# A change to a kernel

A Trainium2 kernel in raw Bass. Each change is traced through the code before it is run; then its result is given, and at the end why.

## The inputs

From the reference program:

~~~python
D_MODEL = 1024
BATCH = 1
SEQ = 1024
DEPTH = 2
DEC_BATCH = 1
DEC_SEQ = 32
PAST_LEN = 256
CHUNK = 64
HEAD_DIM = 64
SWA_HEADS = 8
SWA_KV_HEADS = 2
SWA_GROUP = SWA_HEADS // SWA_KV_HEADS
WINDOW = 128
WIN_CHUNKS = WINDOW // CHUNK
FOX_HEADS = 8
FOX_QBLK = 128
D_FF = 4 * D_MODEL
ROPE_THETA = 10000.0
EPS = 1e-6
SCALE = HEAD_DIM ** -0.5
W_QS = SWA_HEADS * HEAD_DIM
W_KS = SWA_KV_HEADS * HEAD_DIM
W_QF = FOX_HEADS * HEAD_DIM
SPLITS = tuple(np.cumsum([W_QS, W_KS, W_KS, W_QF, W_QF, W_QF]).tolist())
N_IN = SPLITS[-1] + FOX_HEADS
MIX_WIDTH = W_QS + W_QF
kernel_name = "hymba_swa_sink_fox_stream_step"
_drawn_inputs = setup_inputs
def setup_inputs(seed: int = 0) -> dict:
    key = jax.random.key(seed)
    ks = jax.random.split(key, 24)
    f32 = jnp.float32
    keep = min(WINDOW, PAST_LEN)
    nrm = lambda k, shape, s=1.0: (jax.random.normal(k, shape, f32) * s).astype(f32)
    return {
        "x_prompt": nrm(ks[0], (BATCH, SEQ, D_MODEL)),
        "x_sample": nrm(ks[1], (DEC_BATCH, DEC_SEQ, D_MODEL)),
        "c_prompt": nrm(ks[2], (BATCH, D_MODEL)),
        "c_sample": nrm(ks[3], (DEC_BATCH, D_MODEL)),
        "cache_swa_k": nrm(ks[4], (DEPTH, DEC_BATCH, keep, SWA_KV_HEADS, HEAD_DIM)),
        "cache_swa_v": nrm(ks[5], (DEPTH, DEC_BATCH, keep, SWA_KV_HEADS, HEAD_DIM)),
        "cache_fox_k": nrm(ks[6], (DEPTH, DEC_BATCH, PAST_LEN, FOX_HEADS, HEAD_DIM)),
        "cache_fox_v": nrm(ks[7], (DEPTH, DEC_BATCH, PAST_LEN, FOX_HEADS, HEAD_DIM)),
        "cache_fox_logf": jax.nn.log_sigmoid(nrm(ks[8], (DEPTH, DEC_BATCH, PAST_LEN, FOX_HEADS)) + 2.0),
        "w_in": nrm(ks[9], (DEPTH, D_MODEL, N_IN), D_MODEL ** -0.5),
        "b_forget": 2.0 + nrm(ks[10], (DEPTH, FOX_HEADS), 0.5),
        "sinks": nrm(ks[11], (DEPTH, SWA_HEADS), 0.5),
        "w_out": nrm(ks[12], (DEPTH, MIX_WIDTH, D_MODEL), MIX_WIDTH ** -0.5),
        "w_up": nrm(ks[13], (DEPTH, D_MODEL, D_FF), D_MODEL ** -0.5),
        "w_down": nrm(ks[14], (DEPTH, D_FF, D_MODEL), D_FF ** -0.5),
        "w_ada": nrm(ks[15], (DEPTH, D_MODEL, 6 * D_MODEL), D_MODEL ** -0.5),
        "b_ada": nrm(ks[16], (DEPTH, 6 * D_MODEL), 0.01),
        "g_pre_mix": 1.0 + nrm(ks[17], (DEPTH, D_MODEL), 0.05),
        "g_post_mix": 1.0 + nrm(ks[18], (DEPTH, D_MODEL), 0.05),
        "g_pre_mlp": 1.0 + nrm(ks[19], (DEPTH, D_MODEL), 0.05),
        "g_post_mlp": 1.0 + nrm(ks[20], (DEPTH, D_MODEL), 0.05),
    }
def setup_inputs(seed=0):
    import zlib
    import numpy as np
    out = dict(_drawn_inputs(seed))
    spreads = {}
    factors = {'sinks': 8.0, 'b_ada': 2.828}
    for name, (base, spread) in spreads.items():
        noise = np.random.default_rng([zlib.crc32(name.encode()), seed]).standard_normal(out[name].shape)
        drawn = base * np.exp(spread * noise) if base else spread * noise
        out[name] = __import__('jax').numpy.asarray(drawn.astype(out[name].dtype))
    for name, factor in factors.items():
        out[name] = (out[name] * factor).astype(out[name].dtype)
    return out
~~~

## The kernel

This version passes the check below. Parts that the changes do not touch are left out, as marked.

~~~python
from contextlib import ExitStack
import numpy as np
import concourse.bass as bass
from concourse import mybir
ALU = mybir.AluOpType
ACT = mybir.ActivationFunctionType
AX = mybir.AxisListType
F32 = mybir.dt.float32
F32R = mybir.dt.float32r
BF16 = mybir.dt.bfloat16
P = 128
D = 1024
KT = D // P
SEQ, NEW = 1024, 32
TOK = SEQ + NEW
NCH = 3
CH = TOK // NCH
TT = SEQ // P
TAIL = TOK - P
NEWP = P - NEW
DEPTH = 2
HD = 64
NH_S, NKV, NH_F = 8, 2, 8
# ... lines 24 to 32 left out
N_ADA = 6 * D // 256
N_ADA1 = 2 * D // 256
ADA_SLOT = [0, 1, 2, 4, 3, 5, 0, 1]
# ... lines 36 to 40 left out
SLOTW = KT * 264
FOX_ORDER = [6, 7, 4, 5, 2, 3, 0, 1]
NPRE1, NPOST1, NPRE2, NPOST2 = range(4)
# ... lines 44 to 49 left out
def build(nc, a):
    ctx = ExitStack()
    with ctx:
        base = 16512
        def at(name, shape, dt, off):
            return nc.alloc_sbuf_tensor_at(name, shape, dt, offset=base + off)
        def sem(name):
            return ctx.enter_context(nc.semaphore(name))
        FM = KT * TOK * 4
# ... lines 59 to 64 left out
        xr = at("xr", [P, KT, TOK], F32, FM)
# ... lines 66 to 68 left out
        mt = o + 2 * FM
# ... lines 70 to 82 left out
        sz = dz + 6 * SLOTW * 4
# ... lines 84 to 102 left out
        k1 = [at("k1a", [P, SEQ], F32R, o + 20480), at("k1b", [P, SEQ], F32R, dz + 8192)]
# ... lines 104 to 114 stand in the diff
        apt = at("apt", [P, 3, P], F32, o + 17792)
        fs = at("fs", [NH_F, PAST + NEW], F32, o + 19328)
        fsn = at("fsn", [NH_F, PAST + NEW], F32, o + 20480)
        ada_w = [at(f"ada_w{i}", [P, 2048], F32, dz + i * SLOTW * 4) for i in range(6)]
        ada_v = [at(f"ada_v{i}", [P, 2048], F32, 6 * TOK * 4 + i * FM) for i in range(2)]
        cz = sz + 8192
# ... lines 121 to 127 left out
        ident = small("ident", [P, P], F32)
# ... lines 129 to 135 left out
        vt = small("vt", [P, 80], F32)
        mod = small("mod", [P, 48, 2], F32)
        coef = small("coef", [P, 4, KT, 2], F32)
        sc = small("sc", [P, 2, KT], F32)
# ... lines 140 to 150 left out
        qs_new = small("qs_new", [P, 4, NEW], F32)
        ks_new = small("ks_new", [P, NEW], F32)
        vs_new = small("vs_new", [P, P], F32)
        st = small("st", [P, 4, 20], F32)
# ... lines 155 to 162 stand in the diff
        fd = nc.dram_tensor("f_rows", [NH_F, 2, SEQ], F32, kind="Internal").ap()
        S = {}
        def sm(name):
            if name not in S:
                S[name] = sem(name)
            return S[name]
        def wait_apart(e, held, *waits):
            values = [e.to_reg(v) for _, v in waits]
            e.wait_ge(sm(held[0]), held[1])
# ... lines 172 to 178 stand in the diff
            sm(f"x_saved{i}")
        PJ = [("t", u, i) for u in range(N_TM) for i in range(TT + 1)] + \
             [("f", b, j, c) for b in range(N_FM) for j in range(2) for c in range(NCH)]
# ... lines 182 to 209 left out
        def _(sp):
            for n_, t in enumerate((ident, onesd, tri)):
                sp.dma_start(t[:, :], a["consts"][:, n_ * P:(n_ + 1) * P]).then_inc(sm("const_in"), 16)
# ... lines 213 to 224 stand in the diff
            with sp.Fori(0, DEPTH) as l:
# ... lines 226 to 235 left out
                for n_, c_ in (("s_swa_k", "cache_swa_k"), ("s_swa_v", "cache_swa_v")):
                    sp.dma_start(a[n_][l1, 0:WIN - NEW, :], a[c_][l1, NEW:WIN, :]).then_inc(sm("cache_copied"), 16)
                wait_apart(sp, ("cb_ok", 1), ("w_lo", l * NW))
                for b in range(N_ADA1):
                    slot = ADA_SLOT[b]
                    if b == 2:
                        wait_apart(sp, ("cb_ok", 1), ("w_used", l * NW))
                    if b >= 6:
                        wait_apart(sp, ("cb_ok", 1), ("ada_mm", l * N_ADA + b - 5))
                    sp.dma_start(ada_w[slot][:, :].rearrange("p (k n) -> p k n", k=KT),
                                 a["w_ada"][l1, :, b * 256:(b + 1) * 256].rearrange("l (k p) n -> p (l k) n", p=P)).then_inc(sm(f"ada_in{slot}"), 16)
                for c in range(NCH):
                    sp.wait_ge(sm("x_ready"), l * 6 + 1 + c)
                    sp.dma_start(xd[:, :, c * CH:(c + 1) * CH], xr[:, :, c * CH:(c + 1) * CH]).then_inc(sm(f"x_saved{c}"), 16)
                sp.wait_ge(sm("ada_mm"), l * N_ADA + N_ADA1)
                for n in range(N_TM + N_FM):
                    c0, w = TM_COLS[n] if n < N_TM else ((C_QF, 256), (C_QF + 256, 256), (C_KF, 256), (C_KF + 256, 256))[n - N_TM]
                    load_w(l, n, a["w_in"][l1, :, c0:c0 + w].rearrange("l (k p) n -> p (l k) n", p=P))
                    if n == 1:
# ... lines 255 to 258 left out
                        sp.dma_start(a["s_swa_k"][l1, WIN - NEW:WIN, :].rearrange("l p n -> (l p) n"), ro[TT % 2][NEWP:P, 0:P]).then_inc(sm("out_ks"), 16)
                        sp.dma_start(a["s_swa_v"][l1, WIN - NEW:WIN, :].rearrange("l p n -> (l p) n"), vs[NEWP:P, TT, :]).then_inc(sm("out_v"), 16)
                sp.wait_ge(sm("ev_act"), l * n_act(NPJ) + n_act(45))
                sp.dma_start(a["p_fox_v"][l1, :, :].rearrange("l (i p) n -> p (l i) n", p=P), vf[:, 0:TT, :]).then_inc(sm("out_v"), 16)
                sp.dma_start(a["s_fox_v"][l1, :, :].rearrange("l p n -> (l p) n"), vf[NEWP:P, TT, :]).then_inc(sm("out_v"), 16)
                sp.wait_ge(sm("logf_ok"), l + 1)
                sp.dma_start(a["p_fox_logf"][l1, :, :].rearrange("l (i p) n -> p (l i) n", p=P), logf[:, 0:TT, :]).then_inc(sm("out_small"), 16)
                sp.dma_start(a["s_fox_logf"][l1, :, :].rearrange("l p n -> (l p) n"), logf[NEWP:P, TT, :]).then_inc(sm("out_small"), 16)
                def load_ada(b):
                    sp.dma_start(ada_v[b % 2][:, :].rearrange("p (k n) -> p k n", k=KT),
                                 a["w_ada"][l1, :, (N_ADA1 + b) * 256:(N_ADA1 + b + 1) * 256].rearrange("l (k p) n -> p (l k) n", p=P)
                                 ).then_inc(sm(f"ada_v_in{b % 2}"), 16)
# ... lines 271 to 273 left out
                for i in range(TT + 1):
                    sp.wait_ge(sm("ko_ev"), l * (TT + 1) + i + 1)
                    if i < TT:
                        sp.dma_start(a["p_fox_k"][l1, i * P:(i + 1) * P, :].rearrange("l p n -> (l p) n"), ko[i % 2][:, :]).then_inc(sm(f"ko_out{i % 2}"), 16)
                    else:
                        sp.dma_start(a["s_fox_k"][l1, :, :].rearrange("l p n -> (l p) n"), ko[i % 2][NEWP:P, :]).then_inc(sm(f"ko_out{i % 2}"), 16)
                sp.wait_ge(sm("f_lo"), 2 * (l + 1))
                sp.dma_start(fd, frow[:, :, :].bitcast(F32)).then_inc(sm("f_kept"), 16)
                for b in range(2, 16):
                    wait_apart(sp, ("cb_ok", 1), ("ada_mm", l * N_ADA + N_ADA1 + b - 1))
                    load_ada(b)
                wait_apart(sp, ("const_in", 64), ("f_kept", (l + 1) * 16), ("fz_ok", 5 * (l + 1)))
                def load_rows(t, h):
                    row = fd[bass.ds(t * 2 + h, 1), :, :].rearrange("h s n -> (h s) n")
                    sp.dma_start(k2[h][64:66, :].bitcast(F32), row).then_inc(sm(f"frow_in{h}"), 16)
                    sp.dma_start(q2[h][66:68, :].bitcast(F32), row).then_inc(sm(f"frow_in{h}"), 16)
                load_rows(0, 0)
                load_rows(0, 1)
                with sp.Fori(1, 4) as t:
# ... lines 293 to 299 stand in the diff
                for d in range(2):
                    sp.dma_start(cks[:, :, d, :], a["cache_swa_k"][l1, :, :].rearrange("l p (g e) -> (l p) g e", g=NKV)).then_inc(sm("cache_in"), 16)
                sp.dma_start(cvs[:, :], a["cache_swa_v"][l1, :, :].rearrange("l p n -> (l p) n")).then_inc(sm("cache_in"), 16)
# ... lines 303 to 306 left out
                for c in range(NCH):
# ... lines 308 to 319 left out
                for c in range(NCH):
                    sp.wait_ge(sm("x_ready"), l * 6 + 4 + c)
                    sp.dma_start(xd[:, :, c * CH:(c + 1) * CH], xr[:, :, c * CH:(c + 1) * CH]).then_inc(sm(f"x_saved{c}"), 16)
# ... lines 323 to 330 left out
                for c in range(NCH):
# ... lines 332 to 344 stand in the diff
            sp.wait_ge(sm("out_ks"), 16 * DEPTH * 2)
            sp.wait_ge(sm("out_small"), 16 * DEPTH * 2)
            sp.wait_ge(sm("cache_copied"), 16 * DEPTH * 2)
            for c in range(NCH):
# ... lines 349 to 351 left out
        def _(pool):
            pool.memset(zerob[:, :], 0.0).then_inc(sm("zero_ok"), 1)
            pool.memset(epst[:, :], EPS).then_inc(sm("eps_ok"), 1)
            with pool.Fori(0, DEPTH) as l:
# ... lines 356 to 367 left out
                wait_apart(pool, ("zero_ok", 1), ("x_ready", l * 6 + 6))
                pool.memset(y[:, :, :], 0.0).then_inc(sm("y_zero"), 1)
        @block.scalar
        def _(act):
            def copy(out, in_, **kw):
                return act.activation(out, in_, ACT.Copy, **kw)
# ... lines 374 to 376 left out
            for i in range(TT + 1):
                for hf in range(2):
                    q = 2 * i + hf
# ... lines 380 to 386 stand in the diff
                if wb is None:
                    act.wait_ge(sm("w_used"), l * NW + max(0, n - 1))
                    act.wait_ge(sm(f"raw_in{n % 2}"), (l * USES[n % 2] + slot_uses(n) + 1) * 16)
                else:
                    cnt, used = wb
                    act.wait_ge(sm("w_used"), used)
                    act.wait_ge(sm(f"raw_in{n % 2}"), cnt)
                copy(wh[n % 2][:, 0:w], raw[n % 2][:, 0:w]).then_inc(sm("w_hi"), 1)
# ... lines 395 to 406 left out
            def pre_sq(l, nu, c):
                cs = slice(c * CH, (c + 1) * CH)
                act.wait_ge(sm("x_ready"), l * 6 + 1 + (3 if nu == NPRE2 else 0) + c)
                act.activation(sq[:, :, cs], xr[:, :, cs], ACT.Square).then_inc(sm("sq_ok"), 1)
            def pre_hi(l, nu, c):
                cs = slice(c * CH, (c + 1) * CH)
                act.wait_ge(sm("h_full"), l * 6 + (3 if nu == NPRE2 else 0) + c + 1)
                copy(hh[:, :, cs], th[:, :, cs]).then_inc(sm("h_hi"), 1)
# ... lines 415 to 418 left out
                act.activation(sq[:, :, cs], y[:, :, cs], ACT.Square).then_inc(sm("sq_ok"), 1)
# ... lines 420 to 425 stand in the diff
                pre_hi(l, NPRE1, 0)
                act.wait_ge(sm("ada_mm"), l * N_ADA + N_ADA1)
                split_hi(l, 0)
                norm_rb(l, NPRE1, 2)
                pre_hi(l, NPRE1, 1)
                split_hi(l, 1)
                pre_hi(l, NPRE1, 2)
                nr = 0
                for q, it in enumerate(PJ):
                    if it[0] == "t":
                        _, u, i = it
                        b = q % 4
                        if by_act(it):
# ... lines 439 to 443 left out
                            if u == 0:
                                copy(vs[:, i, :], ps[:, b, P:256]).then_inc(sm("ev_act"), 1)
                            else:
                                copy(vf[:, i, (u - 3) * 256:(u - 2) * 256], ps[:, b, 0:256]).then_inc(sm("ev_act"), 1)
                        if u < 3:
# ... lines 449 to 454 left out
                            copy(dst, src).then_inc(sm("rtr_ev"), 1)
# ... lines 456 to 458 left out
                    else:
# ... lines 460 to 462 left out
                        copy(dst[:, 2 * (blk % 2) + j, c * CH:(c + 1) * CH], ps[:, q % 4, 0:CH]).then_inc(sm("ev_act"), 1)
# ... lines 464 to 488 left out
                def k_hi(g):
                    r = slice(64 * g, 64 * g + 64)
                    copy(sk1[g][0:64, :], ks[r, 0:SEQ]).then_inc(sm("sk_hi"), 1)
                    copy(sk1[g][64:128, :], ks[r, 0:SEQ]).then_inc(sm("sk_hi"), 1)
                def v_hi(g):
# ... lines 494 to 497 left out
                    copy(dst, src).then_inc(sm("sv_hi"), 1)
                def q_hi(w):
# ... lines 500 to 502 left out
                    for d in range(2):
                        r = slice(64 * d, 64 * d + 64)
                        copy(sq1[w % 2][r, d:4:2, :], qs[r, 2 * g:2 * g + 2, i * P:(i + 1) * P], scale=SCALE).then_inc(sm("sq_hi"), 1)
# ... lines 506 to 520 left out
                def pt_hi(w):
# ... lines 522 to 525 left out
                    copy(spth[w % 2][:, 0:nk, :, :],
                         ps[:, 4:4 + nk, :].rearrange("p k (h n) -> p k h n", h=4)).then_inc(sm("st_hi"), 1)
# ... lines 528 to 533 stand in the diff
                k_hi(0)
                q_hi(0)
# ... lines 536 to 553 left out
                def stack_hi(t, h, part, first=False):
                    pr = l * 4 + t
                    r = slice(64 * h, 64 * h + 64)
                    t1 = bass.ds(t, 1)
                    act.wait_ge(sm("fs_mm"), pr * 16 if h or first else pr * 16 - 8)
                    if part == 0:
                        src = qf[r, t1, 0:SEQ].rearrange("p t n -> p (t n)")
                        copy(q1[h][r, :], src, scale=SCALE).then_inc(sm("fq_hi"), 1)
                        copy(q2[h][0:64, :], src, scale=SCALE).then_inc(sm("fq_hi"), 1)
                    else:
                        src = kf[r, t1, 0:SEQ].rearrange("p t n -> p (t n)")
                        copy(k1[h][0:64, :], src).then_inc(sm("fq_hi"), 1)
                        copy(k1[h][64:128, :], src).then_inc(sm("fq_hi"), 1)
# ... lines 567 to 577 left out
                def o_hi(t, b):
                    act.wait_ge(sm("pv_mm"), (l * 4 + t) * 8 + (6, 8)[b])
# ... lines 580 to 582 left out
                def fox_pair(t, first, last):
                    pr = act.snap(l * 4 + t)
                    def pt_hi(e):
                        i = FOX_ORDER[e % 8]
                        jb = (e // 2) % 2
                        act.wait_ge(sm("pv_mm"), pr * 8 + (max(0, e // 2 - 1) if first else e // 2 - 1))
                        for bb in range(NBT[e]):
# ... lines 590 to 592 left out
                            copy(pth[jb][:, k0:k1_, (i % 2) * P:(i % 2 + 1) * P],
                                 ps[:, 4 + g % 2, 0:(k1_ - k0) * P].rearrange("p (k n) -> p k n", n=P)).then_inc(sm("ft_hi"), 1)
                    for e in range(16):
                        if e < 15:
                            expo(t, e + 1)
# ... lines 598 to 605 stand in the diff
                            vsrc = vf[:, 0:TT, bass.ds(t * P, P)].rearrange("p t (a n) -> p t a n", n=64)
                            copy(vdst, vsrc).then_inc(sm("fv_hi"), 1)
                            if not first:
                                o_hi(t - 1, 1)
                        if e in (8, 9) and not last:
                            stack_hi(t + 1, 0, e - 8)
                        if e == 13:
                            o_hi(t, 0)
                stack_hi(0, 0, 0, True)
# ... lines 615 to 631 left out
                copy(fsn[:, :], ps[0:NH_F, 3, 0:PAST + NEW], scale=-1.0).then_inc(sm("ck_ev"), 1)
                copy(aqs[:, 0:4, :], qs_new[:, :, :], scale=SCALE).then_inc(sm("aq_ok"), 1)
                copy(aqs[:, 4:8, :], qf[:, :, SEQ:TOK], scale=SCALE).then_inc(sm("aq_ok"), 1)
                for w in range(4):
# ... lines 636 to 649 left out
                    if w % 2:
                        act.wait_ge(sm("ao_mm"), l * 4 + w + 1)
                        t0 = 0 if w < 2 else 4
# ... lines 653 to 680 left out
                def mlp_step(m, last):
# ... lines 682 to 686 left out
                    def u_hi(q):
# ... lines 688 to 691 left out
                        copy(uh[:, q // 3, c * CH:(c + 1) * CH], u_t[q % 2][:, :]).then_inc(sm("u_hi"), 1)
# ... lines 693 to 713 left out
                with act.Fori(0, MSTEPS - 1) as m:
# ... lines 715 to 726 stand in the diff
            dve.tensor_copy(cb[:, 0:P], ident[:, :])
            dve.tensor_copy(cb[:, P:4 * P], cload[:, :]).then_inc(sm("cb_ok"), 1)
            dve.wait_ge(sm("silu_a"), 1)
            dve.tensor_scalar(sct[:, 1, :], sct[:, 0, :], 1.0, None, ALU.add).then_inc(sm("silu_b"), 1)
# ... lines 731 to 733 left out
            dve.tensor_tensor(sc[:, :, :].rearrange("p s k -> p (s k)"), ps[:, 7, 0:16], sct[:, 2, :], ALU.mult).then_inc(sm("silu_b"), 1)
# ... lines 735 to 738 left out
            def pre_scale(l, nu, c):
# ... lines 740 to 745 left out
                dve.tensor_tensor(th[:, :, cs], xr[:, :, cs], rb[(nu * 3 + c) % 2][:, None, :].broadcast_to([P, KT, CH]), ALU.mult).then_inc(sm("nt_ok"), 1)
# ... lines 747 to 757 left out
            def post_norm(l, nu, c):
# ... lines 759 to 763 left out
                dve.tensor_tensor(y[:, :, cs], y[:, :, cs], rb[(nu * 3 + c) % 2][:, None, :].broadcast_to([P, KT, CH]), ALU.mult).then_inc(sm("nt_ok"), 1)
# ... lines 765 to 770 left out
                ins.then_inc(sm("x_ready"), 1)
            def coefs(which):
                for n_ in which:
                    m0, add = ((8, 1.0), (16, 0.0), (32, 1.0), (40, 0.0))[n_]
                    ins = dve.scalar_tensor_tensor(out=coef[:, n_, :, :], in0=mod[:, m0:m0 + KT, :], scalar=add,
                                                   in1=vt[:, 48 + 8 * n_:56 + 8 * n_][:, :, None].broadcast_to([P, KT, 2]), op0=ALU.add, op1=ALU.mult)
                ins.then_inc(sm("coef_ok"), 1)
            with dve.Fori(0, DEPTH) as l:
                dve.wait_ge(sm("v_tr"), l + 1)
                dve.tensor_copy(vt[:, :], ps[:, 7, 0:80]).then_inc(sm("vt_ok"), 1)
# ... lines 781 to 784 left out
                dve.wait_ge(sm("lcache_in"), (l + 1) * 16)
# ... lines 786 to 795 stand in the diff
                pre_scale(l, NPRE1, 1)
                pre_lo(l, NPRE1, 0)
                split_lo(l, 0)
                pre_scale(l, NPRE1, 2)
                pre_lo(l, NPRE1, 1)
                split_lo(l, 1)
                pre_lo(l, NPRE1, 2)
                nr = 0
                for q, it in enumerate(PJ):
# ... lines 805 to 811 left out
                    if u < 3:
# ... lines 813 to 832 left out
                        dve.tensor_tensor(dst[:, :, 1, :], t1[:, :, 1, :], t2[:, :, 1, :], ALU.add).then_inc(sm("rope_ok"), 1)
# ... lines 834 to 875 left out
                def row_max(w):
# ... lines 877 to 886 left out
                    dve.tensor_tensor(s4[:, 12:16], s4[:, 4:8], snk[:, 4 * g:4 * g + 4], ALU.add).then_inc(sm("s_smx"), 1)
                def normalize(w):
# ... lines 889 to 892 left out
                    dve.tensor_tensor(s4[:, 16:20], s4[:, 8:12], s4[:, 12:16], ALU.add).then_inc(sm("s_den"), 1)
# ... lines 894 to 897 left out
                    dve.tensor_tensor(pv, pv, s4[:, 16:20][:, :, None].broadcast_to([P, 4, W]), ALU.mult).then_inc(sm("s_norm"), 1)
# ... lines 899 to 902 left out
                                      spth[w % 2][:, 0:nk, :, :].rearrange("p k h n -> p k (h n)").bitcast(F32), ALU.subtract).then_inc(sm("st_lo"), 1)
# ... lines 904 to 912 stand in the diff
                k_lo(0)
                q_lo(0)
                q_lo(1)
                for w in range(-1, 18):
# ... lines 917 to 928 left out
                    if w == 0:
# ... lines 930 to 937 stand in the diff
                    t1 = bass.ds(t, 1)
                    dve.wait_ge(sm("fq_hi"), pr * 8 + 4 * h + 2 * part + 2)
                    if part == 0:
                        dve.scalar_tensor_tensor(out=q1[h][ro_, :], in0=qf[r, t1, 0:SEQ].rearrange("p t n -> p (t n)"), scalar=SCALE,
                                                 in1=q1[h][r, :].bitcast(F32), op0=ALU.mult, op1=ALU.subtract).then_inc(sm("fq_lo"), 1)
                    else:
                        dve.tensor_tensor(k2[h][0:64, :], kf[r, t1, 0:SEQ].rearrange("p t n -> p (t n)"), k1[h][r, :].bitcast(F32),
                                          ALU.subtract).then_inc(sm("fq_lo"), 1)
                def row_max(t, e):
# ... lines 947 to 950 left out
                    dve.wait_ge(sm("fs_mm"), pr * 16 + e + 1)
# ... lines 952 to 978 left out
                def fox_pair(t, first, last):
                    for e in range(16):
# ... lines 981 to 988 left out
                        if e < 15:
# ... lines 990 to 997 stand in the diff
                            dve.tensor_tensor(half(fvl), vf[:, 0:TT, bass.ds(t * P, P)].rearrange("p t (a n) -> p t a n", n=64),
# ... lines 999 to 1001 left out
                        if e in (9, 10) and not last:
                            stack_lo(t + 1, 0, e - 9)
                        if e == 13:
                            o_lo(t, 0)
                stack_lo(0, 0, 0)
# ... lines 1007 to 1012 stand in the diff
                fox_pair(3, False, True)
                pt_lo(3, 15)
                o_lo(3, 1)
                for w in range(4):
                    W = WIN + NEW if w < 2 else PAST + NEW
                    s4 = st[:, w, :]
                    dve.wait_ge(sm("a_mm"), l * 4 + w + 1)
                    if w < 2:
# ... lines 1021 to 1024 left out
                        dve.tensor_tensor(s4[:, 3:4], s4[:, 1:2], ssnk[:, 0, w:w + 1], ALU.add).then_inc(sm("a_smx"), 1)
                        dve.wait_ge(sm("a_es"), l * 2 + w + 1)
                        dve.wait_ge(sm("a_exp"), l * 4 + w + 1)
                        dve.tensor_tensor(s4[:, 4:5], s4[:, 2:3], s4[:, 3:4], ALU.add).then_inc(sm("a_den"), 1)
# ... lines 1029 to 1038 left out
                    if w % 2:
                        t0 = 0 if w < 2 else 4
                        dve.wait_ge(sm("ao_hi"), 2 * l + w // 2 + 1)
                        dve.tensor_tensor(hl[:, t0:t0 + 4, SEQ:TOK], ps[:, 3, 0:P].rearrange("p (t n) -> p t n", t=4),
                                          hh[:, t0:t0 + 4, SEQ:TOK].bitcast(F32), ALU.subtract).then_inc(sm("ao_lo"), 1)
# ... lines 1044 to 1056 left out
                def mlp_step(m, last):
# ... lines 1058 to 1077 left out
                    for q in range(24):
# ... lines 1079 to 1085 left out
                        dve.tensor_tensor(y[:, kt, cs], ps[:, DB[last][q], 0:CH], y[:, kt, cs], ALU.add).then_inc(sm("d_add"), 1)
                        if last and q == 20:
                            post_norm(l, NPOST2, 0)
                with dve.Fori(0, MSTEPS - 1) as m:
                    mlp_step(m, False)
# ... lines 1091 to 1096 stand in the diff
                pe.matmul(out, w_hi, m_hi, start=start and k == 0, stop=False)
                pe.matmul(out, w_hi, m_lo, start=False, stop=False)
                return pe.matmul(out, w_lo, m_hi, start=False, stop=stop and k == nk - 1)
            pe.wait_ge(sm("const_in"), 64)
# ... lines 1101 to 1118 stand in the diff
                pe.wait_ge(sm("ln_ok"), idx - 1 if nu * 3 + c else idx)
                for k in range(KT):
# ... lines 1121 to 1131 stand in the diff
                for b in range(N_ADA1):
# ... lines 1133 to 1143 stand in the diff
                    if nr >= 2:
                        pe.wait_ge(sm("rtr_ev"), l * NR + nr - 1)
                    for j in range(1 if u == 0 else 2):
                        ins = pe.transpose(ps[:, 4 + nr % 2, j * P:(j + 1) * P], ro[nr % 2][:, j * P:(j + 1) * P], ident[:, :])
                    ins.then_inc(sm("rtr_mm"), 1)
                pending = None
                for q, it in enumerate(PJ):
# ... lines 1151 to 1162 left out
                    if it[0] == "t":
                        _, u, i = it
                        w = TM_COLS[u][1]
                        t0 = i * P if i < TT else TAIL
                        ts = slice(t0, t0 + P)
                        if u == 0:
                            pe.wait_ge(sm("h_ok"), l * 6 + (t0 + P - 1) // CH + 1)
# ... lines 1170 to 1191 left out
                for i in range(TT + 1):
                    if i >= 2:
                        pe.wait_ge(sm("ko_ev"), l * (TT + 1) + i - 1)
                    t0 = i * P if i < TT else TAIL
# ... lines 1196 to 1225 left out
                def p_transposes(w):
# ... lines 1227 to 1229 left out
                    for kb in range(W // P):
                        for hd in range(4):
                            ins = pe.transpose(ps[:, 4 + kb, hd * P:(hd + 1) * P], pbuf[w % 2][:, hd * W + kb * P:hd * W + (kb + 1) * P], ident[:, :])
                    ins.then_inc(sm("st_mm"), 1)
                def products(w):
                    g, i = w // 8, w % 8
# ... lines 1236 to 1242 stand in the diff
                    todo = [(kb, d) for kb in range(len(kbs)) for d in range(2)]
# ... lines 1244 to 1261 left out
                def scores(t, e, first=False):
# ... lines 1263 to 1266 left out
                    if e % 8 == 0:
                        pe.wait_ge(sm("fq_lo"), pr * 4 + 2 * h + 2)
                        pe.wait_ge(sm(f"frow_in{h}"), (pr + 1) * 32)
# ... lines 1270 to 1275 left out
                    pe.matmul(ps[:, 2 * (e % 2) + nb - 1, w - P:w], identb, causb, start=False, stop=True).then_inc(sm("fs_mm"), 1)
                def p_transposes(t, e, first):
# ... lines 1278 to 1280 left out
                    for bb in range(NBT[e]):
# ... lines 1282 to 1284 left out
                        for kb in range(k0, k1_):
                            ins = pe.transpose(ps[:, 4 + g % 2, (kb - k0) * P:(kb - k0 + 1) * P], pbuf[e % 2][:, kb * P:(kb + 1) * P], ident[:, :])
                        ins.then_inc(sm("ft_mm"), 1)
                def products(t, jj):
                    pr = l * 4 + t
                    h, J, jb = jj // 4, 3 - jj % 4, jj % 2
# ... lines 1291 to 1296 stand in the diff
                        pe.wait_ge(sm("fv_lo"), pr + 1)
                    vsl = slice(64 * h, 64 * h + P)
                    for kb in range(2 * J + 2):
# ... lines 1300 to 1302 left out
                        for wv, mv in ((fvh, mh), (fvh, ml), (fvl, mh)):
                            ins = pe.matmul(out, wv[:, kb, vsl], mv, start=False, stop=(kb == 2 * J + 1 and wv is fvl), skip_group_check=True)
                    ins.then_inc(sm("pv_mm"), 1)
                def fox_pair(t, first, last):
                    for e in range(16):
# ... lines 1308 to 1314 left out
                        elif e == 0 and not first:
# ... lines 1316 to 1321 stand in the diff
                fox_pair(3, False, True)
# ... lines 1323 to 1327 left out
                for c in range(2):
                    for t in range(4):
                        pe.transpose(ps[:, c, t * P:(t + 1) * P], ckf[:, c, t * P:(t + 1) * P], ident[:, :])
# ... lines 1331 to 1336 left out
                pe.matmul(ps[0:NH_F, 3, 2 * P:2 * P + NEW], lcs[:, 1, :], onesd[:, 0:NEW], start=False, stop=True,
                          skip_group_check=True).then_inc(sm("ck_tr"), 1)
# ... lines 1339 to 1405 left out
                def mlp_step(m, last):
# ... lines 1407 to 1421 left out
                    for q in range(24):
# ... lines 1423 to 1435 left out
                        if last and q in (13, 21):
                            mean(l, NPOST2, q // 8 - 1)
# ... lines 1438 to 1441 left out
                mean(l, NPOST2, 2)
            pe.wait_ge(sm("x_ready"), DEPTH * 6 + 3)
            for i in range(TT + 1):
# ... lines 1445 to 1454 stand in the diff
    caus = np.where(q > k, NEG, 0.0)
    w = np.arange(256)[None, :]
    win = np.where(((k < 64) & (w >= 192)) | ((k >= 64) & (w < 64)), NEG, 0.0)
    consts = np.concatenate([np.eye(P), np.full((P, P), 1.0 / D), (k <= q) * 1.0, caus, win], 1).astype(np.float32)
    half = HD // 2
# ... lines 1460 to 1465 left out
def kernel(x_prompt, x_sample, c_prompt, c_sample, cache_swa_k, cache_swa_v, cache_fox_k, cache_fox_v,
# ... lines 1467 to 1471 left out
    A = lambda x: np.ascontiguousarray(np.asarray(x))
    rows = lambda g: A(g).reshape(DEPTH, KT, P)
    sk = A(sinks)
    ins = {
        "x_prompt": A(x_prompt).reshape(SEQ, D), "x_sample": A(x_sample).reshape(NEW, D),
        "c_rows": np.concatenate([A(c_prompt).reshape(KT, P), A(c_sample).reshape(KT, P)]),
        "cache_swa_k": A(cache_swa_k).reshape(DEPTH, WIN, P), "cache_swa_v": A(cache_swa_v).reshape(DEPTH, WIN, P),
        "cache_fox_k": A(cache_fox_k).reshape(DEPTH, PAST, 512), "cache_fox_v": A(cache_fox_v).reshape(DEPTH, PAST, 512),
        "cache_fox_logf": A(cache_fox_logf).reshape(DEPTH, PAST, NH_F),
# ... lines 1481 to 1505 left out
~~~

## The check

Each version is built for the chip and then run in the instruction-level simulator with its race detector on. The run must end, and the outputs must be finite and agree with the reference within bounds. A version can fail by a data race, a semaphore race, a deadlock, NaN or inf, wrong values, a read of memory that it has not written, or a refusal by the build. The simulator fills memory that was never written with NaN and refuses most reads of bytes that still belong to an earlier tile.

## Change 1, to the kernel above

~~~diff
--- before.py
+++ after.py
@@ -104,11 +104,11 @@
         k2 = [at("k2a", [P, SEQ], F32R, dz + 12288), at("k2b", [P, SEQ], F32R, dz + 16384)]
         pth = [at(f"pth{i}", [P, 8 - 2 * i, 256], F32R, dz + 20480 + i * 16384) for i in range(2)]
         ptl = [at(f"ptl{i}", [P, 8 - 2 * i, 256], F32R, dz + 28672 + i * 14336) for i in range(2)]
-        ckf = at("ckf", [P, 2, 512], F32, o)
-        cvf = at("cvf", [P, 2, 512], F32, o + 4096)
+        ckf = at("ckf", [P, 2, 512], F32, o + 25728)
+        cvf = at("cvf", [P, 2, 512], F32, o + 42624)
         kft = at("kft", [P, 4, PAST + NEW], F32, o + 8192)
-        cks = at("cks", [P, NKV, 2, HD], F32, o + 12800)
-        cvs = at("cvs", [P, P], F32, o + 13824)
+        cks = at("cks", [P, NKV, 2, HD], F32, o + 25728 + TOK * 4)
+        cvs = at("cvs", [P, P], F32, o + 25728 + TOK * 4 + 1024)
         kst = at("kst", [P, NKV, WIN + NEW], F32, o + 14336)
         aqs = at("aqs", [P, 8, NEW], F32, o + 15616)
         ap = at("ap", [P, PAST + NEW], F32, o + 16640)
@@ -155,8 +155,10 @@
         epst = small("epst", [P, 1], F32)
         vrow = at("vrow", [80, P], F32, sz + 6400)
         crow = at("crow", [16, P], F32, sz + 6912)
-        xrow = [at(f"xrow{i}", [P, D], F32, i * 4096) for i in range(2)]
-        orow = [at(f"orow{i}", [P, D], F32, i * 4096) for i in range(2)]
+        xrow = [at(f"xrow{i}", [P, D], F32, i * 4096) for i in range(8)]
+        orow = [at(f"orow{i}", [P, D], F32, i * 4096) for i in range(8)]
+        mrow = [at(f"mrow{i}", [2, 2048], F32, 4 * TOK * 4 + i * FM) for i in range(2)]
+        mrow4 = [at("mrow4a", [2, 1024], F32, sz), at("mrow4b", [2, 1024], F32, mt)]
         cload = at("cload", [P, 3 * P], F32, dz)
         ps = nc.alloc_psum_tensor("ps", [P, 8, 512], F32)
         xd = nc.dram_tensor("x_kept", [P, KT, TOK], F32, kind="Internal").ap()
@@ -172,7 +174,9 @@
             for (name, _), v in zip(waits, values):
                 e.wait_ge(sm(name), v)
         for i in range(2):
-            sm(f"xrow_in{i}"), sm(f"ada_v_in{i}"), sm(f"raw_in{i}"), sm(f"frow_in{i}"), sm(f"ko_out{i}"), sm(f"fin_out{i}")
+            sm(f"ada_v_in{i}"), sm(f"raw_in{i}"), sm(f"frow_in{i}"), sm(f"ko_out{i}")
+        for i in range(8):
+            sm(f"xrow_in{i}")
         for i in range(6):
             sm(f"ada_in{i}")
         for i in range(NCH):
@@ -213,12 +217,12 @@
             sp.dma_start(cload[:, :], a["consts"][:, 3 * P:6 * P]).then_inc(sm("const_in"), 16)
             sp.dma_start(crow[:, :], a["c_rows"]).then_inc(sm("c_in"), 16)
             for i in range(TT + 1):
-                if i >= 2:
-                    sp.wait_ge(sm("x_tr"), 2 * (i - 1))
+                if i >= 8:
+                    sp.wait_ge(sm("x_tr"), 2 * (i - 7))
                 if i < TT:
-                    sp.dma_start(xrow[i % 2][:, :], a["x_prompt"][i * P:(i + 1) * P, :]).then_inc(sm(f"xrow_in{i % 2}"), 16)
+                    sp.dma_start(xrow[i % 8][:, :], a["x_prompt"][i * P:(i + 1) * P, :]).then_inc(sm(f"xrow_in{i % 8}"), 16)
                 else:
-                    sp.dma_start(xrow[i % 2][0:NEW, :], a["x_sample"]).then_inc(sm(f"xrow_in{i % 2}"), 16)
+                    sp.dma_start(xrow[i % 8][0:NEW, :], a["x_sample"]).then_inc(sm(f"xrow_in{i % 8}"), 16)
             def load_w(l, n, src, wbase=None):
                 wait_apart(sp, ("const_in", 64), ("w_lo", (l * NW + max(0, n - 1)) if wbase is None else wbase - 1))
                 sp.dma_start(w_view(raw[n % 2], n), src).then_inc(sm(f"raw_in{n % 2}"), 16)
@@ -293,7 +297,7 @@
                     for h in range(2):
                         sp.wait_ge(sm("fs_mm"), (l * 4 + t) * 16 - 8 + 8 * h)
                         load_rows(t, h)
-                sp.wait_ge(sm("pv_mm"), (l + 1) * 4 * 8)
+                sp.wait_ge(sm("fs_mm"), (l * 4 + 3) * 16)
                 cs = (a["cache_fox_k"], a["cache_fox_v"])
                 for t, c_ in zip((ckf, cvf), cs):
                     sp.dma_start(t[:, :, :], c_[l1, :, :].rearrange("l (c p) n -> p (l c) n", p=P)).then_inc(sm("cache_in"), 16)
@@ -332,13 +336,14 @@
                     sp.wait_ge(sm(f"x_saved{c}"), (l * 2 + 2) * 16)
                 sp.dma_start(xr[:, :, :], xd).then_inc(sm("x_loaded"), 16)
             for i in range(TT + 1):
-                sp.wait_ge(sm("fin_ev"), 2 * (i + 1))
+                sp.wait_ge(sm("fin_ev0"), i + 1)
+                sp.wait_ge(sm("fin_ev1"), i + 1)
                 if i < TT:
-                    sp.dma_start(a["y_prompt"][i * P:(i + 1) * P, :], orow[i % 2][:, :]).then_inc(sm(f"fin_out{i % 2}"), 16)
+                    sp.dma_start(a["y_prompt"][i * P:(i + 1) * P, :], orow[i % 8][:, :]).then_inc(sm("fin_out0" if i == 0 else "fin_out"), 16)
                 else:
-                    sp.dma_start(a["y_sample"], orow[i % 2][NEWP:P, :]).then_inc(sm(f"fin_out{i % 2}"), 16)
-            sp.wait_ge(sm("fin_out0"), 16 * 5)
-            sp.wait_ge(sm("fin_out1"), 16 * 4)
+                    sp.dma_start(a["y_sample"], orow[i % 8][NEWP:P, :]).then_inc(sm("fin_out0" if i == 0 else "fin_out"), 16)
+            sp.wait_ge(sm("fin_out0"), 16)
+            sp.wait_ge(sm("fin_out"), 16 * TT)
             sp.wait_ge(sm("ko_out0"), 16 * DEPTH * 5)
             sp.wait_ge(sm("ko_out1"), 16 * DEPTH * 4)
             sp.wait_ge(sm("out_v"), 16 * DEPTH * 4)
@@ -380,7 +385,7 @@
                     act.wait_ge(sm("x_tr"), q + 1)
                     w = P if i < TT else NEW
                     ins = copy(xr[:, 4 * hf:4 * hf + 4, i * P:i * P + w],
-                               ps[:, q % 2, 0:4 * w].rearrange("p (t n) -> p t n", t=4))
+                               ps[:, q % 4, 0:4 * w].rearrange("p (t n) -> p t n", t=4))
                     ins.then_inc(*((sm("x_ready"), NCH) if q == 2 * TT + 1 else (sm("x_put"), 1)))
             def split_hi(l, n, wb=None):
                 w = w_size(n)
@@ -420,6 +425,9 @@
             with act.Fori(0, DEPTH) as l:
                 pre_sq(l, NPRE1, 0)
                 pre_sq(l, NPRE1, 1)
+                for h in range(2):
+                    act.wait_ge(sm("ada_mm"), l * N_ADA + 4 * (h + 1))
+                    copy(mrow4[h][:, :].rearrange("p (b n) -> p b n", b=2), ps[0:2, 2 * h:2 * h + 2, :]).then_inc(sm("mrow4_ok"), 1)
                 norm_rb(l, NPRE1, 0)
                 pre_sq(l, NPRE1, 2)
                 norm_rb(l, NPRE1, 1)
@@ -528,6 +536,7 @@
                 def o_hi(w):
                     g, i = w // 8, w % 8
                     act.wait_ge(sm("so_mm"), l * 16 + w + 1)
+                    copy(mrow[g][:, i * 256:(i + 1) * 256], ps[0:2, 6 + w % 2, 256:512])
                     copy(hh[:, 2 * g:2 * g + 2, i * P:(i + 1) * P],
                          ps[:, 6 + w % 2, 0:256].rearrange("p (t n) -> p t n", t=2)).then_inc(sm("so_hi"), 1)
                 act.wait_ge(sm("w_used"), l * NW + W_WO0)
@@ -598,8 +607,8 @@
                         elif not last:
                             expo(t + 1, 0)
                         pt_hi(e)
-                        if e < 2:
-                            stack_hi(t, 1, e)
+                        if e in (2, 3):
+                            stack_hi(t, 1, e - 2)
                         if e == 1:
                             act.wait_ge(sm("pv_mm"), pr * 8)
                             vdst = fvh[:, :, :].rearrange("p t (a n) -> p t a n", n=64)[:, :, 0:3:2, :]
@@ -715,12 +724,10 @@
                     mlp_step(m, False)
                 mlp_step(MSTEPS - 1, True)
             for i in range(TT + 1):
-                for hf in range(2):
-                    q = 2 * i + hf
-                    act.wait_ge(sm("fin_tr"), q + 1)
-                    if i >= 2 and hf == 0:
-                        act.wait_ge(sm(f"fin_out{i % 2}"), (i // 2) * 16)
-                    copy(orow[i % 2][:, hf * 512:(hf + 1) * 512], ps[:, q % 2, :]).then_inc(sm("fin_ev"), 1)
+                act.wait_ge(sm("fin_tr"), 2 * i + 1)
+                if i >= 8:
+                    act.wait_ge(sm("fin_out0"), 16)
+                copy(orow[i % 8][:, 0:512], ps[:, (2 * i) % 4, :]).then_inc(sm("fin_ev0"), 1)
         @block.vector
         def _(dve):
             dve.wait_ge(sm("const_in"), 64)
@@ -786,10 +793,10 @@
                 dve.tensor_scalar(lcs[:, 0, :], lc[:, 0, :], float(D), None, ALU.mult).then_inc(sm("lcs_ok"), 1)
                 dve.wait_ge(sm("lcs_ok"), 2 * l + 1)
                 dve.scalar_tensor_tensor(out=lcs[:, 1, :], in0=lc[:, 1, :], scalar=float(D), in1=lcs[:, 0, :], op0=ALU.mult, op1=ALU.add).then_inc(sm("lcs_ok"), 1)
-                dve.wait_ge(sm("ada_mm"), l * N_ADA + N_ADA1)
+                dve.wait_ge(sm("mod_mm"), 2 * l + 1)
                 dve.tensor_tensor(mod[:, 0:2 * N_ADA1, :], ps[:, 6, 0:4 * N_ADA1].rearrange("p (j s) -> p j s", s=2),
                                   vt[:, 0:2 * N_ADA1][:, :, None].broadcast_to([P, 2 * N_ADA1, 2]), ALU.add).then_inc(sm("ada_ev"), 1)
-                dve.wait_ge(sm("ada_ev"), l * 17 + 1)
+                dve.wait_ge(sm("ada_ev"), 2 * l + 1)
                 coefs([0])
                 dve.wait_ge(sm("coef_ok"), 2 * l + 1)
                 pre_scale(l, NPRE1, 0)
@@ -904,9 +911,6 @@
                 def o_lo(w):
                     g, i = w // 8, w % 8
                     dve.wait_ge(sm("so_hi"), l * 16 + w + 1)
-                    j = 2 * (N_ADA1 + w)
-                    dve.tensor_tensor(mod[:, j:j + 2, :], ps[:, 6 + w % 2, 256:260].rearrange("p (j s) -> p j s", s=2),
-                                      vt[:, j:j + 2][:, :, None].broadcast_to([P, 2, 2]), ALU.add).then_inc(sm("ada_ev"), 1)
                     dve.tensor_tensor(hl[:, 2 * g:2 * g + 2, i * P:(i + 1) * P], ps[:, 6 + w % 2, 0:256].rearrange("p (t n) -> p t n", t=2),
                                       hh[:, 2 * g:2 * g + 2, i * P:(i + 1) * P].bitcast(F32), ALU.subtract).then_inc(sm("so_lo"), 1)
                 dve.wait_ge(sm("nsnk_ok"), l + 1)
@@ -930,8 +934,6 @@
                         k_lo(1)
                     if w == 8:
                         v_lo(1)
-                dve.wait_ge(sm("ada_ev"), (l + 1) * 17)
-                coefs([1, 2, 3])
                 def stack_lo(t, h, part):
                     pr = l * 4 + t
                     r, ro_ = slice(64 * h, 64 * h + 64), slice(64 - 64 * h, 128 - 64 * h)
@@ -990,8 +992,8 @@
                             normalize(t, e + 1)
                         elif not last:
                             normalize(t + 1, 0)
-                        if e < 2:
-                            stack_lo(t, 1, e)
+                        if e in (3, 4):
+                            stack_lo(t, 1, e - 3)
                         if e == 1:
                             dve.wait_ge(sm("fv_hi"), l * 4 + t + 1)
                             half = lambda t_: t_[:, :, :].rearrange("p t (a n) -> p t a n", n=64)[:, :, 0:3:2, :]
@@ -1007,6 +1009,11 @@
                 stack_lo(0, 0, 1)
                 row_max(0, 0)
                 normalize(0, 0)
+                dve.wait_ge(sm("mod_mm"), 2 * (l + 1))
+                dve.tensor_tensor(mod[:, 2 * N_ADA1:48, :], ps[:, 7, 0:96 - 4 * N_ADA1].rearrange("p (j s) -> p j s", s=2),
+                                  vt[:, 2 * N_ADA1:48][:, :, None].broadcast_to([P, 48 - 2 * N_ADA1, 2]), ALU.add).then_inc(sm("ada_ev"), 1)
+                dve.wait_ge(sm("ada_ev"), 2 * (l + 1))
+                coefs([1, 2, 3])
                 fox_pair(0, True, False)
                 with dve.Fori(1, 3) as t:
                     fox_pair(t, False, False)
@@ -1091,6 +1098,11 @@
                 mlp_step(MSTEPS - 1, True)
                 post_norm(l, NPOST2, 1)
                 post_norm(l, NPOST2, 2)
+            for i in range(TT + 1):
+                dve.wait_ge(sm("fin_tr"), 2 * i + 2)
+                if i >= 8:
+                    dve.wait_ge(sm("fin_out0"), 16)
+                dve.tensor_copy(orow[i % 8][:, 512:1024], ps[:, (2 * i + 1) % 4, :]).then_inc(sm("fin_ev1"), 1)
         @block.tensor
         def _(pe):
             def three(out, w_hi, w_lo, m_hi, m_lo, k, nk, start=True, stop=True):
@@ -1101,18 +1113,19 @@
             pe.wait_ge(sm("c_in"), 16)
             pe.transpose(ps[:, 7, 0:16], crow[:, :], ident[0:16, 0:16]).then_inc(sm("c_tr"), 1)
             for i in range(TT + 1):
-                pe.wait_ge(sm(f"xrow_in{i % 2}"), 16 * (i // 2 + 1))
+                pe.wait_ge(sm(f"xrow_in{i % 8}"), 16 * (i // 8 + 1))
                 w = P if i < TT else NEW
                 for hf in range(2):
                     q = 2 * i + hf
-                    if q >= 2:
-                        pe.wait_ge(sm("x_put"), q - 1)
+                    if q >= 4:
+                        pe.wait_ge(sm("x_put"), q - 3)
                     for k in range(4):
-                        ins = pe.transpose(ps[:, q % 2, k * w:(k + 1) * w], xrow[i % 2][0:w, (4 * hf + k) * P:(4 * hf + k + 1) * P], ident[0:w, 0:w])
+                        ins = pe.transpose(ps[:, q % 4, k * w:(k + 1) * w], xrow[i % 8][0:w, (4 * hf + k) * P:(4 * hf + k + 1) * P], ident[0:w, 0:w])
                     ins.then_inc(sm("x_tr"), 1)
             pe.wait_ge(sm("zero_ok"), 1)
             pe.wait_ge(sm("cb_ok"), 1)
             pe.wait_ge(sm("silu_b"), 3)
+            pe.wait_ge(sm("x_ready"), NCH)
             def mean(l, nu, c):
                 idx, s = l * 12 + nu * 3 + c, (nu * 3 + c) % 2
                 pe.wait_ge(sm("sq_ok"), idx + 1)
@@ -1121,11 +1134,14 @@
                     ins = pe.matmul(ps[:, 4 + s, 0:CH], onesd[:, :], sq[:, k, c * CH:(c + 1) * CH], start=(k == 0), stop=(k == KT - 1))
                 ins.then_inc(sm("mean_ok"), 1)
             def modulate(out, w):
+                for k in range(KT):
+                    ins = pe.matmul(out, sc[:, :, k], w[:, k * 256:(k + 1) * 256], start=(k == 0), stop=(k == KT - 1), skip_group_check=True)
+                ins.then_inc(sm("ada_mm"), 1)
+            def mod_columns(out, rows):
                 for j in range(2):
-                    for k in range(KT):
-                        ins = pe.matmul(out[:, 2 * j:2 * j + 2], w[:, k * 256 + j * P:k * 256 + (j + 1) * P], sc[:, :, k],
-                                        start=(k == 0), stop=(k == KT - 1), skip_group_check=True)
-                ins.then_inc(sm("ada_mm"), 1)
+                    ins = pe.matmul(out[:, 2 * j:2 * j + 2], rows[:, j * P:(j + 1) * P], ident[0:2, 0:2], start=(j == 0), stop=(j == 1),
+                                    skip_group_check=True)
+                return ins
             with pe.Fori(0, DEPTH) as l:
                 wait_apart(pe, ("zero_ok", 1), ("ln_ok", l * 12), ("d_add", l * MSTEPS * 24))
                 seen = {}
@@ -1133,11 +1149,16 @@
                     slot = ADA_SLOT[b]
                     seen[slot] = seen.get(slot, 0) + 1
                     pe.wait_ge(sm(f"ada_in{slot}"), (l * ADA_SLOT.count(slot) + seen[slot]) * 16)
-                    modulate(ps[:, 6, 4 * b:4 * b + 4], ada_w[slot])
+                    modulate(ps[0:2, b // 2, (b % 2) * 256:(b % 2) * 256 + 256], ada_w[slot])
                 pe.wait_ge(sm("vrow_in"), (l + 1) * 32)
                 pe.transpose(ps[:, 7, 0:80], vrow[:, :], ident[0:80, 0:80]).then_inc(sm("v_tr"), 1)
-                for c in range(NCH):
-                    mean(l, NPRE1, c)
+                mean(l, NPRE1, 0)
+                for b in range(N_ADA1):
+                    pe.wait_ge(sm("mrow4_ok"), l * 2 + b // 4 + 1)
+                    ins = mod_columns(ps[:, 6, 4 * b:4 * b + 4], mrow4[b // 4][:, (b % 4) * 256:(b % 4 + 1) * 256])
+                ins.then_inc(sm("mod_mm"), 1)
+                mean(l, NPRE1, 1)
+                mean(l, NPRE1, 2)
                 def transposes(nr):
                     u = ROPES[nr][0]
                     pe.wait_ge(sm("rope_ok"), l * NR + nr + 1)
@@ -1236,7 +1257,7 @@
                     if w >= 2:
                         pe.wait_ge(sm("so_lo"), l * 16 + w - 1)
                     pe.wait_ge(sm(f"ada_v_in{w % 2}"), (l * 8 + w // 2 + 1) * 16)
-                    modulate(ps[:, 6 + w % 2, 256:260], ada_v[w % 2])
+                    modulate(ps[0:2, 6 + w % 2, 256:512], ada_v[w % 2])
                     pe.wait_ge(sm("st_lo"), l * 16 + w + 1)
                     pe.wait_ge(sm("sv_lo"), l * 2 + g + 1)
                     kbs = [0] if i == 0 else [i - 1, i]
@@ -1291,6 +1312,7 @@
                     bank, half = (6, J - 2) if J >= 2 else (7, J)
                     if h == 0 and J in (3, 1):
                         pe.wait_ge(sm("fo_lo"), pr * 2)
+                        pe.wait_ge(sm("ada_ev"), 2 * (l + 1))
                         pe.matmul(ps[:, bank, :], zerob[:, :], cb[:, :], start=True, stop=False, skip_group_check=True)
                     pe.wait_ge(sm("ft_lo"), pr * 24 + BT[2 * jj + 2])
                     if jj == 0:
@@ -1316,6 +1338,9 @@
                             products(t - 1, 7)
                 scores(0, 0, True)
                 scores(0, 1, True)
+                for b in range(16):
+                    ins = mod_columns(ps[:, 7, 4 * b:4 * b + 4], mrow[b // 8][:, (b % 8) * 256:(b % 8 + 1) * 256])
+                ins.then_inc(sm("mod_mm"), 1)
                 fox_pair(0, True, False)
                 with pe.Fori(1, 3) as t:
                     fox_pair(t, False, False)
@@ -1445,10 +1470,10 @@
                 t0 = i * P if i < TT else TAIL
                 for hf in range(2):
                     q = 2 * i + hf
-                    if q >= 2:
-                        pe.wait_ge(sm("fin_ev"), q - 1)
+                    if q >= 4:
+                        pe.wait_ge(sm(f"fin_ev{hf}"), i - 1)
                     for k in range(4):
-                        ins = pe.transpose(ps[:, q % 2, k * P:(k + 1) * P], xr[:, 4 * hf + k, t0:t0 + P], ident[:, :])
+                        ins = pe.transpose(ps[:, q % 4, k * P:(k + 1) * P], xr[:, 4 * hf + k, t0:t0 + P], ident[:, :])
                     ins.then_inc(sm("fin_tr"), 1)
 def constants():
     k, q = np.arange(P)[:, None], np.arange(P)[None, :]
~~~

### Trace

1. The diff in order.
   - `ckf`, `cvf`, `cks`, `cvs` move to `o + 25728`, `o + 42624`, and 4224 and 5248 past the first.
   - `xrow` and `orow` grow from 2 to 8 slots of 4096 B. `mrow` ([2, 2048] x2) and `mrow4` ([2, 1024] x2) are new.
   - `xrow_in0..7` replace two semaphores. `fin_out0`/`fin_out` and `fin_ev0`/`fin_ev1` replace the old pairs.
   - The SP cache load waits on `fs_mm` instead of `pv_mm`.
   - Input and final transposes use `q % 4`, and the final evacuation is split between ACT and DVE.
   - `modulate` produces a [2, 256] row. `mod_columns` turns rows into columns in bank 6 (first 8 blocks) and bank 7 (other 16).
   - `mod_mm` and `mrow4_ok` are new; `ada_ev` goes from 17 to 2 per layer.
   - `stack_hi` for h=1 moves to e 2, 3, and `stack_lo` to e 3, 4.

2. Input rows. Slots end at 32768, below FM = 33792, so they stay under `xr`. SP at i=8 waits `x_tr` >= 2, which means row 0's two groups are transposed; PE had already waited `xrow_in0` >= 16. The second load makes 32, and PE at i=8 waits 16*(8//8+1) = 32. Only one DMA on that semaphore is in flight at a time.
   PE at q=4 waits `x_put` >= 1, at q=9 6, at q=17 14. The old tenant of bank q%4 was q-4, whose copy is number q-3. The last ACT copy raises `x_ready` instead, and no wait needs an 18th `x_put`.

3. Row form of `modulate`. Blocks b=0..7 go to bank b//2, half b%2. lhsT is [128, 2], rhs [128, 256], so the output is two partitions by 256 columns: one bank, legal. Does the odd block's `start` spoil the even one? By the Trainium skill on PSUM, `first_mm` clears bits, not data, and the even group is finished.
   Are banks 0 to 3 free? In layer 0 the added `pe.wait_ge(sm("x_ready"), NCH)` follows the last input copy. In layer 1 the `d_add` wait, l*MSTEPS*24, follows the last MLP evacuation.

4. ACT reads banks `2*h:2*h+2` after `ada_mm` >= 4 and 8. At 4, blocks 0..3 fill banks 0 and 1 while PE goes on in 2 and 3. No bank is shared. `mrow4[b // 4]` with offset (b%4)*256 matches the rearranged two-bank copy.

5. Can the reordered start deadlock? ACT runs pre_sq 0 and 1, then both copies, then norm_rb 0. PE runs eight modulates, `v_tr`, mean 0 (`sq_ok` 1), `mod_columns` (`mrow4_ok` 1, 2), then mean 1 (`sq_ok` 2), then mean 2 (`ln_ok` 1). SP reloads slots 0 and 1 for b=6, 7 at `ada_mm` 1 and 2, which PE reaches without any of ACT's work in this layer. Every wait has an earlier producer, so there is no cycle.

6. `mod_columns` has K=2, out [128, 2]. j=0 starts and clears the bank's bits; j=1 has no start and finds cleared bits, so it overwrites. The next block's start leaves earlier columns' data. b=7 ends at column 32 = `4*N_ADA1`; b=15 of the second set ends at 64 = 96-32. Orientation: row s, column n becomes partition n, column s, as `(j s)` expects. The identity supplies exact ones.

7. Bytes of `mrow4`: `sz`..+4096 and `mt`..+4096. `vrow` starts at `sz + 6400`, clear of it. The other tenants of that window stand in lines left out, so nothing printed shows an overlap there.

8. `mrow`: 16896..25088 and the same plus FM. `ada_v` starts at 25344, clear. The plane size TOK*4 = 4224 puts `mrow` on planes 4 and 5. Sliding-window outputs fill planes 0..3 of `hh`/`hl`. Writes begin after `so_mm` 1, when PE has already passed the projections.
   Does the un-incremented copy `copy(mrow[g]...)` reach PE? Eight w times 256 columns fill each buffer. ACT is a strict FIFO, and its later `fq_hi` copies feed DVE's `fq_lo`, which PE waits for in `scores(0, 0)` before `mod_columns`. The unchanged `cb` pair relies on the same form: the second copy carries the increment.

9. Is the bank half still held when `modulate` for w+2 overwrites `[256:512]`? PE waits `so_lo` >= w-1 in the loop's numbering. DVE's `o_lo` follows `so_hi`, which follows the `mrow` copy on ACT. For w=2 that is `so_lo` 1, meaning w=0 was evacuated. Closed.

10. Second modulation in bank 7. The previous reader is `o_lo(15)`, before `stack_lo(0,0,...)` on DVE, so `fq_lo` covers it. DVE waits `mod_mm` 2(l+1), reads bank 7, and raises `ada_ev` to 2(l+1). PE's zeroing matmul for J=1 in bank 7 waits exactly that. DVE does this before `fox_pair(0)`, needing only PE work ahead of PE's `fox_pair`: no cycle. For t=1..3 the value is already met. The first-half wait `ada_ev` 2l+1 also agrees. `mrow` is read by PE before any fox output is written over planes 4 and 5, since ACT's `o_hi(0,0)` waits `pv_mm` 6, later in PE's order.

11. Cache moves. 42624-25728 = 16896 = 4*TOK*4, the size of a four-plane tensor; `qs` 16896, `ks` 4224 and `vs` 4608 add to 25728. That points to `qf` then `kf`, though the declarations are left out. `ckf` would take plane 0 columns 0..1023, leaving SEQ:TOK for `aqs`; `cks` and `cvs` take plane 1 columns 0..383.
   Is plane 0 or 1 still read at `fs_mm` (l*4+3)*16? All scores of t=0..2 are done, and each needed its `fq_lo`, hence its ACT and DVE stack reads. Pair 3 reads plane 3. SP's preceding loop ends on the same value at t=3, h=1.

12. Stack shift. `fq_hi`/`fq_lo` order stays h=0 before h=1, and t+1 still starts at e 8/9. ACT at e=2, 3 and DVE at e=3, 4 supply `scores(t, 8)`, which needs `fq_lo` pr*4+4; the work up to those trips uses only h=0 scores. The waits stay inside the functions.

13. Final rows. For q >= 4 PE waits `fin_ev{hf}` >= i-1: q=4 needs 1, q=17 needs 7, each the evacuation of q-4. ACT takes even banks and DVE odd. Slot 0 is reused at i=8 after `fin_out0` 16. SP waits both counts at i+1 and ends on 16 and 16*8 = 128, the DMAs issued. Banks 2 and 3 are free once `x_ready` DEPTH*6+3 follows the last post norm.

14. No printed line gives a fault. The riskiest new access is the early cache load over live-looking tensors, closed by `sp.wait_ge(sm("fs_mm"), (l * 4 + 3) * 16)`; the remaining doubt is the unprinted tenants of `sz` and `mt`. The forecast is a pass.

Verdict before the run: it passes the check (chance of passing: 77 in 100).

### Result

The version passed the check.

## Why change 1 passed

A near version failed with a data race:

~~~text
PsumBankConflict: PSUM bank conflict (core 0): PE WRITE(ps) and the earlier Activation READ(ps) both use PSUM bank 0, partitions 0-31, and nothing orders them: the earlier instruction is Activation instruction #18 and engine PE is only synchronized with Activation instructions through #15.
Prior Instruction I-1011 : ACT Activation wait:S[x_tr]>=17 out=[dt.float32@xr_54_set+1024:[[8448, 128], [1056, 4], [1, 32]]] in=[dt.float32@ps_set:[[4096, 128], [1, 128]], 0, 1, 0] func=ActivationFunctionType.Copy  update:S[x_put]++1
[cut]
~~~

From that version to this one:

~~~diff
--- before.py
+++ after.py
@@ -1126,4 +1126,5 @@
             pe.wait_ge(sm("cb_ok"), 1)
             pe.wait_ge(sm("silu_b"), 3)
+            pe.wait_ge(sm("x_ready"), NCH)
             def mean(l, nu, c):
                 idx, s = l * 12 + nu * 3 + c, (nu * 3 + c) % 2
~~~

The place most likely to break was the reuse of bank 0. The change moves the first eight modulations from bank 6 to `ps[0:2, b // 2, ...]`, banks 0 to 3, which are also the banks of the input transposes through `q % 4`.

Without a further wait, ACT can still be reading those banks when PE reaches `modulate`. PE's last input wait, at q=17, is `x_put` >= 14. The copies for q=14 to 17 (banks 2, 3, 0, 1) therefore have no `x_put` wait behind them. In layer 0 the `wait_apart` on `ln_ok` and `d_add` asks for 0 and orders nothing.

`pe.wait_ge(sm("x_ready"), NCH)` closes this: the last copy, q=17, alone raises `x_ready` by NCH, and ACT's queue is strict FIFO.

The near version differs by that one line. Its message names the ACT copy that waits `S[x_tr]>=17`: q=16, bank 0, reading 4*32 = 128 columns. The PE write is likely the first `modulate`, into partitions 0 and 1, hence quadrant 0-31; the cut message does not print it.

The deciding rule is in the message and in the Trainium skill's PSUM page: two engines must not touch one bank and quadrant unordered.

On a chip. No chip run of this version is shown, and a pass in the simulator leaves that open.

The trace in hindsight. Step 3 decided it: it asked whether banks 0 to 3 are free and closed the question with the added `x_ready` wait for layer 0 and `d_add` for layer 1. That is the line whose absence the near run punishes.

One slip stands in step 1: the old `fin_ev` was a single semaphore, not a pair; step 13 does not rest on it. The counts in steps 2, 6, 8, 11 and 13 recompute as stated: `x_put` 14, columns 32 and 64, bytes 16896 to 25088, threshold (l*4+3)*16, `fin_ev1` 7.

Step 14 ranked the early cache load as the riskiest access; the near run shows that the bank reuse of step 3 hung on one line.

Steps 7 and 11 rested on declarations left out. The pass settles, in the simulator, the doubts about `sz` and `mt` and about the cache tensors' new places.

To carry over. When a matmul output moves into PSUM banks that an earlier phase evacuates on another engine, count which evacuations the producer has really waited for, the last ones included, and check whether a loop-scaled wait asks for 0 on the first trip.
